# A change to a kernel

A Trainium2 kernel in Tile. Each change is traced through the code before it is run; then its result is given, and at the end why.

## The inputs

From the reference program:

~~~python
D_MODEL = 1024
BATCH = 1
SEQ = 256
DEPTH = 2
DEC_BATCH = 8
DEC_SEQ = 4
PAST_LEN = 2048
PAGE_SIZE = 128
HEAD_DIM = 128
DN_HEADS = 4
DN_DK = HEAD_DIM
DN_DV = HEAD_DIM
DN_QKV = 2 * DN_HEADS * DN_DK + DN_HEADS * DN_DV
CONV_W = 4
RET_HEADS = 4
RET_DK = HEAD_DIM
RET_DV = HEAD_DIM
RET_WIDTH = RET_HEADS * RET_DV
ROPE_BASE = 10000.0
ML_HEADS = 4
ML_DK = HEAD_DIM
ML_DV = HEAD_DIM
ML_WIDTH = ML_HEADS * ML_DV
D_FF = 4 * D_MODEL
CHUNK = 64
DEEPNORM_ALPHA = (2 * DEPTH) ** 0.25
DEEPNORM_BETA = (8 * DEPTH) ** -0.25
LN_EPS = 1e-5
RMS_EPS = 1e-6
PROJ_SIZES = (DN_QKV, DN_HEADS * DN_DV, DN_HEADS, DN_HEADS,
              RET_HEADS * RET_DK, RET_HEADS * RET_DK, RET_WIDTH, RET_WIDTH,
              ML_HEADS * ML_DK, ML_HEADS * ML_DK, ML_WIDTH, ML_WIDTH, ML_HEADS, ML_HEADS,
              3 * D_MODEL)
PROJ_WIDTH = sum(PROJ_SIZES)
kernel_name = 'hybrid_deltanet_retention_mlstm_step'
~~~

The reference program's inputs, by name, type and shape:

~~~text
x_prompt: float32 [1, 256, 1024]
x_sample: float32 [8, 4, 1024]
state_dn_conv: float32 [2, 8, 3, 1536]
state_dn_S: float32 [2, 8, 4, 128, 128]
state_ret_R: float32 [2, 8, 4, 128, 128]
state_ml_C: float32 [2, 8, 4, 128, 128]
state_ml_n: float32 [2, 8, 4, 128]
state_ml_m: float32 [2, 8, 4]
w_in: float32 [2, 1024, 9232]
dn_conv_w: float32 [2, 4, 1536]
dn_A_log: float32 [2, 4]
dn_dt_bias: float32 [2, 4]
dn_norm_w: float32 [2, 128]
ml_i_bias: float32 [2, 4]
ml_f_bias: float32 [2, 4]
ml_norm_w: float32 [2, 512]
w_br_a: float32 [2, 512, 1024]
w_br_b: float32 [2, 512, 1024]
w_br_c: float32 [2, 512, 1024]
w_out: float32 [2, 1024, 1024]
ln1_g: float32 [2, 1024]
ln1_b: float32 [2, 1024]
w_ff1: float32 [2, 1024, 4096]
w_ff2: float32 [2, 4096, 1024]
ln2_g: float32 [2, 1024]
ln2_b: float32 [2, 1024]
~~~

## The kernel

This version passes the check below. Parts that the changes do not touch are left out, as marked.

~~~python
import math
from contextlib import ExitStack
import numpy as np
import concourse.bass as bass
import concourse.tile as tile
from concourse import mybir
from concourse._compat import with_exitstack
F32 = mybir.dt.float32
F32R = mybir.dt.float32r
BF16 = mybir.dt.bfloat16
I32 = mybir.dt.int32
AF = mybir.ActivationFunctionType
ALU = mybir.AluOpType
AX = mybir.AxisListType
PSUM = bass.MemoryType.PSUM
DRAM = bass.MemoryType.DRAM
P = 128
D = 1024
T = 288
TP = 256
NB = 8
NS = 4
H = 4
L = 2
DFF = 4096
ALPHA = (2 * L) ** 0.25
LN_EPS = 1e-5
RMS_EPS = 1e-6
PAST = 2048
BIG = 1e30
SEG = {}
# ... lines 32 to 37 left out
CVW = 315
SB0 = 259
CONST = {}
_W = 0
# ... lines 42 to 46 left out
CONST_W = _W
def host_consts():
    c = np.zeros((P, CONST_W), np.float32)
    def put(n, a):
        o, s = CONST[n]
        c[:, o:o + s] = a
# ... lines 53 to 55 left out
    pos = np.concatenate([np.arange(TP), np.tile(PAST + np.arange(NS), NB)]).astype(np.float32)
    ang = (pos[:, None] * inv[None, :]).astype(np.float32).astype(np.float64)
    cs, sn = np.cos(ang).T, np.sin(ang).T
# ... lines 59 to 73 left out
    same = (hh[:, None] == hh[None, :]) & (bb[:, None] == bb[None, :])
# ... lines 75 to 123 left out
    return c, m.reshape(P, -1), sel, lgam, np.eye(P, dtype=np.float32), np.tile(np.eye(16, dtype=np.float32).reshape(1, 256), (72, 1))
def const_arrays():
    c, m, sel, _, eye, eye16 = host_consts()
    return {"c_f32": c, "c_msk": m, "c_sel": sel, "c_id": eye, "c_eye": eye16}
@with_exitstack
def tile_trunk(ctx, tc, a, dbg=None, nlayers=L):
    nc = tc.nc
    GAM4 = host_consts()[3]
    V, S, G, PE, SP = nc.vector, nc.scalar, nc.gpsimd, nc.tensor, nc.sync
    def pool(name, bufs, **k):
        return ctx.enter_context(tc.tile_pool(name=name, bufs=bufs, **k))
    cp = pool("cp", 1)
    wp = pool("wp", 3)
    xp = pool("xp", 1)
    bp = pool("bp", 16)
    sp = pool("sp", 3)
    rp = pool("rp", 9)
    hp = pool("hp", 5)
    kp = pool("kp", 1)
    pmm = pool("pmm", 3, space=PSUM)
# ... lines 144 to 146 left out
    def nm(s):
        cnt[0] += 1
        return f"{s}_{cnt[0]}"
    def B(name, dt=F32):
        return bp.tile([P, 1260], dt, tag="B", name=nm(name))
    def u9(tl):
        return tl[:, :1152].rearrange("p (u s) -> p u s", s=P)
    def h4(tl):
        return tl[:, :1152].rearrange("p (h t) -> p h t", t=T)
    def HT(name, dt=F32):
        return hp.tile([P, 512], dt, tag="H", name=nm(name))
    def R(name, dt=F32):
        return rp.tile([P, T], dt, tag="R", name=nm(name))
    def PX(name):
        return pmx.tile([P, 512], F32, tag="px", name=nm(name))
    def PM(name):
        return pmm.tile([P, 512], F32, tag="pm", name=nm(name))
    def K(name, *shape, dt=F32, bufs=None):
        kw = {} if bufs is None else {"bufs": bufs}
        return kp.tile([P] + list(shape), dt, tag=name, name=nm(name), **kw)
    def D_(name, ap):
        if dbg is not None:
            dbg(name, ap)
    ident = cp.tile([P, P], F32, name="ident")
# ... lines 171 to 179 left out
    cst = cp.tile([P, CONST_W], F32, name="cst")
    def C(n):
        o, s_ = CONST[n]
        return cst[:, o:o + s_]
    msk = cp.tile([P, 7, P], BF16, name="msk")
    sel = cp.tile([P, 8], F32R, name="sel")
    ones = cp.tile([P, P], F32, name="ones")
    V.memset(ones, 1.0 / 128.0)
    RB = cp.tile([P, T], F32R, name="RB")
    G.memset(RB.bitcast(F32), 0.0)
    vec = cp.tile([P, L, 112], F32, name="vec")
    gbias = cp.tile([P, L, 2], F32, name="gbias")
    G.memset(gbias, 0.0)
    mrow = cp.tile([P, L, NB], F32, name="mrow")
    G.memset(mrow, 0.0)
    VOFF = {}
    def load_consts():
        S.dma_start(cst, a["c_f32"])
        G.dma_start(msk, a["c_msk"].rearrange("p (m s) -> p m s", s=P))
        selr = K("selr", 8)
        S.dma_start(selr, a["c_sel"])
        V.tensor_copy(sel, selr)
    def load_vecs(l):
        st = HT(f"vst{l}")
# ... lines 204 to 218 left out
        ps = PX("vps")
        PE.transpose(ps[:, :r], st[:r, 0:P], ident[:r, :r])
        V.tensor_copy(vec[:, l, :r], ps[:, :r])
    def VEC(l, n_, i):
        return vec[:, l, VOFF[n_] + i:VOFF[n_] + i + 1]
    def split(dst_h, dst_l, src, scale=None):
        if scale is None:
            S.copy(dst_h, src)
            V.tensor_tensor(dst_l, src, dst_h.bitcast(F32), op=ALU.subtract)
        else:
            S.activation(dst_h, src, AF.Copy, scale=scale)
            V.scalar_tensor_tensor(dst_l, src, scale, dst_h.bitcast(F32), op0=ALU.mult, op1=ALU.subtract)
    def stream(W, r0, KT, c0, ncols):
        CW = 2048 // KT
        SW = 1024 // KT
        for c in range(c0, c0 + ncols, CW):
            raw = wp.tile([P, KT, CW], F32, tag="wr", name=nm("wr"))
            SP.dma_start(raw, W[r0:r0 + KT * P, c:c + CW].rearrange("(k p) c -> p k c", p=P))
            for s_ in range(0, CW, SW):
                hi = wp.tile([P, KT, SW], F32R, tag="wh", name=nm("wh"), bufs=2)
                lo = wp.tile([P, KT, SW], F32R, tag="wl", name=nm("wl"), bufs=2)
# ... lines 240 to 243 left out
    def mm3(ps, hi, lo, xh, xl, start=True, stop=True):
        KT = len(xh)
        for k in range(KT):
            PE.matmul(ps, hi[:, k, :], xh[k], start=start and k == 0, stop=False)
            PE.matmul(ps, hi[:, k, :], xl[k], start=False, stop=False)
            PE.matmul(ps, lo[:, k, :], xh[k], start=False, stop=stop and k == KT - 1)
    def rsqrt(out, x, shape):
        f = (lambda n_: R(n_) if shape[0] == T else K(n_, *shape))
        y, t_ = f("rsy"), f("rst")
        V.tensor_scalar(y.bitcast(I32), x.bitcast(I32), 1, None, op0=ALU.logical_shift_right)
        V.tensor_scalar(y.bitcast(I32), y.bitcast(I32), -1, 0x5F1FFFF9, op0=ALU.mult, op1=ALU.add)
        V.tensor_tensor(t_, y, y, op=ALU.mult)
        V.tensor_tensor(t_, t_, x, op=ALU.mult)
        V.tensor_scalar(t_, t_, -0.703952253, 0.703952253 * 2.38924456, op0=ALU.mult, op1=ALU.add)
        V.tensor_tensor(y, y, t_, op=ALU.mult)
        V.tensor_tensor(t_, y, y, op=ALU.mult)
        V.tensor_tensor(t_, t_, x, op=ALU.mult)
        u_ = f("rsu")
        V.tensor_scalar(u_, t_, 0.375, -1.25, op0=ALU.mult, op1=ALU.add)
        V.tensor_tensor(u_, u_, t_, op=ALU.mult)
        V.scalar_tensor_tensor(out, u_, 1.875, y, op0=ALU.add, op1=ALU.mult)
    def bc(col, n):
        return col.unsqueeze(2).to_broadcast([col.shape[0], col.shape[1], n])
    def bcm(m, n):
        return m.unsqueeze(1).to_broadcast([P, n, m.shape[1]])
    GRP = ((0, 4), (4, 8), (8, 9))
    def transpose9(src_p, src_s, evac):
        for g, (u0, u1) in enumerate(GRP):
            ps = PX("tp")
            for u in range(u0, u1):
                src = src_p(u // 4, u % 4) if u < 8 else src_s
                PE.transpose(ps[:, (u - u0) * P:(u - u0 + 1) * P], src, ident)
            evac(u0, u1, ps[:, :(u1 - u0) * P].rearrange("p (u s) -> p u s", s=P))
    def sumsq(dst, src9):
        sq = u9(B("sq"))
        S.activation(sq, src9, AF.Square)
        V.tensor_reduce(dst, sq, axis=AX.X, op=ALU.add)
    XF = xp.tile([P, 8, T], F32, tag="XF", name=nm("XF"))
    XH = xp.tile([P, 8, T], F32R, tag="XH", name=nm("XH"))
    XL = xp.tile([P, 8, T], F32R, tag="XL", name=nm("XL"))
    for f in range(8):
        ps = PX("xps")
# ... lines 286 to 294 left out
    for l in range(nlayers):
# ... lines 296 to 298 left out
        def proj(seg, n, fn):
            for j, hi, lo in stream(w_in, 0, 8, SEG[seg], n):
                ps = PM("pj")
                mm3(ps[:, :T], hi, lo, xh, xl)
                fn(j, ps[:, :T])
# ... lines 304 to 306 left out
        gwh = wp.tile([P, 8, P], F32R, tag="wh", name=nm("gwh"), bufs=2)
        gwl = wp.tile([P, 8, P], F32R, tag="wl", name=nm("gwl"), bufs=2)
# ... lines 309 to 312 left out
        ps = PM("gt")
        mm3(ps[:, :T], gwh, gwl, xh, xl)
        GT = R("GT")
# ... lines 316 to 325 left out
        U = R("U")
        V.tensor_scalar(U, GT, C("sgn"), None, op0=ALU.mult)
        E_ = R("E")
        S.activation(E_, U, AF.Abs)
        S.activation(E_, E_, AF.Exp, scale=-1.0)
        den = R("den")
        V.tensor_scalar(den, E_, 2.0, None, op0=ALU.add)
        V.reciprocal(den, den)
        V.tensor_tensor(E_, E_, den, op=ALU.mult)
        s2 = den
        V.tensor_tensor(s2, E_, E_, op=ALU.mult)
# ... lines 337 to 340 left out
        V.scalar_tensor_tensor(pl, pl, 1.0, E_, op0=ALU.add, op1=ALU.mult)
        V.tensor_scalar(U, U, 0.0, None, op0=ALU.max)
        V.scalar_tensor_tensor(U, pl, 2.0, U, op0=ALU.mult, op1=ALU.add)
        V.tensor_scalar(U, U, sc, None, op0=ALU.mult)
        CS = R("CS")
        V.tensor_tensor_scan(CS, C("rm"), U, 0.0, op0=ALU.mult, op1=ALU.add)
        Fr, gc = CS[32:36], CS[64:68]
        IT = R("IT")
# ... lines 349 to 360 left out
        LB = R("LB")
        def s84(ap):
            return ap[:, TP:T].rearrange("p (b t) -> p b t", t=NS)
# ... lines 364 to 392 left out
        ps = PX("dec")
        PE.matmul(ps[:, :64], ones, dr.rearrange("p i b h -> p (i b h)"), start=True, stop=True)
        DEC = K("DEC", 2, 32)
        V.tensor_scalar(DEC.rearrange("p i x -> p (i x)"), ps[:, :64], 128.0, None, op0=ALU.mult)
        COL = K("COL", 8, 9)
        ps = PX("colp")
# ... lines 399 to 405 left out
        ps = PX("cols")
# ... lines 407 to 413 left out
        EC = K("EC", 6, 9)
        S.activation(EC, COL[:, 2:8, :], AF.Exp)
        beta, acol, gcol = COL[:, 0, :], COL[:, 1, :], COL[:, 2, :]
        egc, emm, egl, ekw, ews = EC[:, 0, :], EC[:, 1, :], EC[:, 3, :], EC[:, 4, :], EC[:, 5, :]
        cd = K("cd", 3, 9)
        ngc, hb, be = cd[:, 0, :], cd[:, 1, :], cd[:, 2, :]
        V.tensor_scalar(ngc, gcol, -1.0, None, op0=ALU.mult)
        V.tensor_scalar(hb, beta, 0.5, None, op0=ALU.mult)
        V.tensor_tensor(be, beta, egc, op=ALU.mult)
        D_(f"COL{l}", COL)
        D_(f"EC{l}", EC)
        conv = {}
        def conv_group(gi, seg):
            CV = B("CV")
# ... lines 428 to 436 left out
            def ev(j, ps):
                S.copy(cv[:, j, 3:SB0], ps[:, :TP])
                S.copy(cvs[:, j, :, 3:7], ps[:, TP:T].rearrange("p (b t) -> p b t", t=NS))
            proj(seg, 512, ev)
            ncv = K("ncv", 4, 27)
# ... lines 442 to 444 left out
            for j in range(4):
                PE.transpose(ps[:27, j * P:(j + 1) * P], ncv[:, j, :], ident)
            nco = HT("nco")
            S.copy(nco[:27, :], ps[:27, :])
            G.dma_start(a["p_dn_conv"][l, 0][:, gi * 512:(gi + 1) * 512], nco[0:3, :])
            G.dma_start(a["s_dn_conv"][l].rearrange("b j c -> (b j) c")[:, gi * 512:(gi + 1) * 512], nco[3:27, :])
            CO = B("CO")
            co = CO[:, :4 * CVW].rearrange("p (h w) -> p h w", w=CVW)
            n = CVW - 3
            V.memset(co[:, :, n:CVW], 0.0)
            for j in range(4):
                S.activation(co[:, j, :n], cv[:, j, 0:n], AF.Copy, scale=VEC(l, "dn_conv_w", gi * 4 + j))
                for w in range(1, 4):
                    V.scalar_tensor_tensor(co[:, j, :n], cv[:, j, w:w + n], VEC(l, "dn_conv_w", 12 * w + gi * 4 + j),
                                           co[:, j, :n], op0=ALU.mult, op1=ALU.add)
            S.activation(CV, CO, AF.Tanh, scale=0.5)
            V.scalar_tensor_tensor(CO, CV, 1.0, CO, op0=ALU.add, op1=ALU.mult)
            cs_ = K(f"cs{gi}", H, NB, NS, bufs=1)
            S.copy(cs_, co[:, :, SB0:SB0 + 56].rearrange("p h (b w) -> p h b w", w=7)[:, :, :, 0:NS])
            conv[seg] = (co, cs_.rearrange("p h b t -> p (h b t)"))
        ssqk = K("ssqk", 2, 9)
        conv_group(1, "dk")
        conv_group(2, "dv")
        conv_group(0, "dq")
        co, cs_ = conv["dk"]
        KR = u9(B("KR"))
        transpose9(lambda c, h: co[:, h, c * P:(c + 1) * P], cs_, lambda u0, u1, ps: S.copy(KR[:, u0:u1], ps))
        sumsq(ssqk[:, 1], KR)
        rqk = K("rqk", 2, 9)
        V.tensor_scalar(ssqk[:, 1], ssqk[:, 1], 4.0 * RMS_EPS, None, op0=ALU.add)
        rsqrt(rqk[:, 1], ssqk[:, 1], [9])
        KH = KR
        V.tensor_tensor(KH, KR, bc(rqk[:, 1], P), op=ALU.mult)
        KT_ = u9(B("KT"))
        transpose9(lambda c, h: KH[:, c * 4 + h], KH[:, 8], lambda u0, u1, ps: S.copy(KT_[:, u0:u1], ps))
        D_(f"KH{l}", KH)
        def rowmask(base, m, c, fresh_mask=True):
            ps = PX("rm")
            if m is not None:
                PE.matmul(ps, msk[:, 0, :], bcm(msk[:, m, :], 4), start=True, stop=False)
            for h in range(H):
                PE.matmul(ps[:, h * P:(h + 1) * P], sel[:, base + h:base + h + 1].to_broadcast([P, P]), RB[:, c * P:(c + 1) * P],
                          start=m is None and h == 0, stop=h == 3)
            return ps.rearrange("p (h t) -> p h t", t=P)
        def rowmask_s(base, m):
            ps = PX("rms")
            PE.matmul(ps[:, :P], msk[:, 0, :], msk[:, m, :], start=True, stop=False)
            for h in range(H):
                PE.matmul(ps[:, 32 * h:32 * h + 32], sel[:, base + h:base + h + 1].to_broadcast([P, P]), RB[:, TP:T], start=False, stop=h == 3)
            return ps[:, :P]
        E2, E1 = u9(B("E2")), u9(B("E1"))
        egl1 = K("egl1", H)
        for c in range(2):
            ps = rowmask(0, 1, c)
            for h in range(H):
                S.activation(E2[:, 4 * c + h], ps[:, h, :], AF.Exp, bias=ngc[:, 4 * c + h:4 * c + h + 1])
            if c == 1:
                S.activation(egl1, ps[:, :, P - 1], AF.Exp)
            ps = rowmask(0, 2, c)
            for h in range(H):
                S.activation(E1[:, 4 * c + h], ps[:, h, :], AF.Exp, bias=gcol[:, 4 * c + h:4 * c + h + 1], scale=-1.0)
        ps = rowmask_s(0, 4)
        S.activation(E2[:, 8], ps, AF.Exp, bias=ngc[:, 8:9])
        ps = rowmask_s(0, 5)
        S.activation(E1[:, 8], ps, AF.Exp, bias=gcol[:, 8:9], scale=-1.0)
        G.tensor_tensor(E1, E1, bc(beta, P), op=ALU.mult)
        MM = E1
        for u0, u1 in GRP:
            ps = PX("G")
            for u in range(u0, u1):
                PE.matmul(ps[:, (u - u0) * P:(u - u0 + 1) * P], KT_[:, u], KT_[:, u], start=True, stop=True)
            V.tensor_tensor(MM[:, u0:u1], E1[:, u0:u1], ps[:, :(u1 - u0) * P].rearrange("p (u s) -> p u s", s=P),
                            op=ALU.mult)
        D_(f"M{l}", MM)
        md = dp.tile([P, 9, P], F32, tag=f"md{l}", name=f"md{l}")
        qd = dp.tile([8, 16, 9, 16], F32, tag=f"qd{l}", name=f"qd{l}")
        SP.dma_start(md, MM)
        MC = R("MC")[:, :256].rearrange("p (i j) -> p i j", j=16)
        XC = R("XC")[:, :256].rearrange("p (i j) -> p i j", j=16)
        SP.dma_start(XC[:72].rearrange("p i j -> p (i j)"), a["c_eye"])
        for b in range(8):
            SP.dma_start(MC[9 * b:9 * b + 9], md[16 * b:16 * b + 16, :, 16 * b:16 * b + 16].rearrange("i u j -> u i j"))
        TC = R("TC")
        for j in range(15):
            n = 15 - j
            tv = TC[:72, :n * (j + 1)].rearrange("p (i j) -> p i j", j=j + 1)
            V.tensor_tensor(tv, MC[:72, j + 1:16, j:j + 1].to_broadcast([72, n, j + 1]),
                            XC[:72, j:j + 1, 0:j + 1].to_broadcast([72, n, j + 1]), op=ALU.mult)
            V.tensor_tensor(XC[:72, j + 1:16, 0:j + 1], XC[:72, j + 1:16, 0:j + 1], tv, op=ALU.subtract)
        for b in range(8):
            SP.dma_start(qd[b].rearrange("i u j -> u i j"), XC[9 * b:9 * b + 9])
        qc = R("qc")[:, :144].rearrange("p (u j) -> p u j", j=16)
        SP.dma_start(qc, qd.rearrange("b i u j -> (b i) u j"))
        QL = u9(B("QL"))
        G.tensor_tensor(QL.rearrange("p u (k j) -> p u k j", j=16), qc.unsqueeze(2).to_broadcast([P, 9, 8, 16]),
                        C("cm16").rearrange("p (k j) -> p k j", j=16).unsqueeze(1).to_broadcast([P, 9, 8, 16]),
                        op=ALU.mult)
        Q16 = u9(B("Q16"))
        V.transpose(Q16, QL)
        E32 = B("E32")[:, :1024].rearrange("p (u s) -> p u s", s=P)
        G.tensor_tensor(E32, MM[:, :8], bcm(C("m32"), 8), op=ALU.mult)
        E128 = MM
        G.tensor_tensor(E128[:, :8], MM[:, :8], bcm(C("m128"), 8), op=ALU.mult)
        def mm4(name, lhs, rhs, u0=0, u1=4):
            ps = PX(name)
            for u in range(u0, u1):
                PE.matmul(ps[:, (u - u0) * P:(u - u0 + 1) * P], lhs(u), rhs(u), start=True, stop=True)
            return ps[:, :(u1 - u0) * P].rearrange("p (u s) -> p u s", s=P)
        Wt = E32
        for c in range(2):
            u0, u1 = 4 * c, 4 * c + 4
            ps = mm4("W", lambda u: E32[:, u], lambda u: Q16[:, u], u0, u1)
            S.copy(Wt[:, u0:u1], ps)
            ps = mm4("Q32", lambda u: QL[:, u], lambda u: Wt[:, u], u0, u1)
            V.tensor_tensor(Q16[:, u0:u1], Q16[:, u0:u1], ps, op=ALU.subtract)
        NT = E32
        for c in range(2):
            u0, u1 = 4 * c, 4 * c + 4
            ps = mm4("NT", lambda u: E128[:, u], lambda u: Q16[:, u], u0, u1)
            S.copy(NT[:, u0:u1], ps)
        co_v, cs_v = conv["dv"]
        R9 = u9(B("R9"))
        transpose9(lambda c, h: co_v[:, h, c * P:(c + 1) * P], cs_v,
                   lambda u0, u1, ps: V.tensor_tensor(R9[:, u0:u1], ps, bc(hb[:, u0:u1], P), op=ALU.mult))
        co_q, cs_q = conv["dq"]
        QS = u9(B("QS"))
        transpose9(lambda c, h: co_q[:, h, c * P:(c + 1) * P], cs_q,
                   lambda u0, u1, ps: S.activation(QS[:, u0:u1], ps, AF.Square))
        V.tensor_reduce(ssqk[:, 0], QS, axis=AX.X, op=ALU.add)
        V.tensor_scalar(ssqk[:, 0], ssqk[:, 0], 4.0 * RMS_EPS, None, op0=ALU.add)
        rsqrt(rqk[:, 0], ssqk[:, 0], [9])
        V.tensor_scalar(rqk[:, 0], rqk[:, 0], float(P) ** -0.5, None, op0=ALU.mult)
        for c in range(2):
            ps = mm4("KQ", lambda u: KT_[:, u], lambda u: co_q[:, u % 4, c * P:(c + 1) * P], 4 * c, 4 * c + 4)
            V.tensor_tensor(E2[:, 4 * c:4 * c + 4], E2[:, 4 * c:4 * c + 4], ps, op=ALU.mult)
        ps = PX("KQs")
        PE.matmul(ps[:, :P], KT_[:, 8], cs_q, start=True, stop=True)
        V.tensor_tensor(E2[:, 8], E2[:, 8], ps[:, :P], op=ALU.mult)
        PT = E2
        KP = KH
        G.tensor_tensor(KP, KH, bc(egl, P), op=ALU.mult)
        OT = u9(B("OT"))
        def solve(c, R0):
            u0, u1 = 4 * c, 4 * c + 4
            ps = mm4("V0", lambda u: Q16[:, u], lambda u: R0[:, u - u0], u0, u1)
            V0 = HT("V0").rearrange("p (u s) -> p u s", s=P)
            S.copy(V0, ps)
            X = V0
            for it in range(3):
                ps = mm4("X", lambda u: NT[:, u], lambda u: X[:, u - u0], u0, u1)
                Xn = HT("X").rearrange("p (u s) -> p u s", s=P)
                V.tensor_tensor(Xn, V0, ps, op=ALU.subtract)
                X = Xn
            return X
        X0 = solve(0, R9[:, 0:4])
        ps = mm4("S1", lambda u: KP[:, u], lambda u: X0[:, u])
        S1 = HT("S1").rearrange("p (u s) -> p u s", s=P)
        S.copy(S1, ps)
        ps = mm4("O0", lambda u: PT[:, u], lambda u: X0[:, u])
        S.copy(OT[:, 0:4], ps)
        ps = mm4("kS", lambda u: KT_[:, 4 + u], lambda u: S1[:, u])
        tmp = HT("tmp").rearrange("p (u s) -> p u s", s=P)
        V.tensor_tensor(tmp, ps, bc(be[:, 4:8], P), op=ALU.mult)
        V.tensor_tensor(R9[:, 4:8], R9[:, 4:8], tmp, op=ALU.subtract)
        ps = mm4("qS", lambda u: co_q[:, u, P:TP], lambda u: S1[:, u])
        qs_ = HT("qs").rearrange("p (u s) -> p u s", s=P)
        V.tensor_tensor(qs_, ps, bc(egc[:, 4:8], P), op=ALU.mult)
        X1 = solve(1, R9[:, 4:8])
        ps = mm4("O1", lambda u: PT[:, 4 + u], lambda u: X1[:, u])
        V.tensor_tensor(OT[:, 4:8], qs_, ps, op=ALU.add)
        ps = mm4("S2", lambda u: KP[:, 4 + u], lambda u: X1[:, u])
        S2 = HT("S2").rearrange("p (u s) -> p u s", s=P)
        for h in range(H):
            V.scalar_tensor_tensor(S2[:, h], S1[:, h], egl1[:, h:h + 1], ps[:, h], op0=ALU.mult, op1=ALU.add)
        G.dma_start(a["p_dn_S"][l, 0].rearrange("h k v -> k h v"), S2)
        def qmask(qs_ap):
            m_ = B("qm")[:, :1024].rearrange("p (h b t) -> p h b t", h=H, b=NB)
            q4 = qs_ap.rearrange("p (h t) -> p h t", h=H)
            for h in range(H):
                G.tensor_tensor(m_[:, h], q4[:, h:h + 1, :].to_broadcast([P, NB, 32]),
                                C("ohr").rearrange("p (b t) -> p b t", b=NB), op=ALU.mult)
            return m_
        def load_state(name, q):
            t_ = sp.tile([P, 8, P], F32, tag="S", name=nm("S"))
            SP.dma_start(t_, a[name][l][2 * q:2 * q + 2].rearrange("b h k v -> k (b h) v"))
            return t_
        def cross(ps, qm, st, q, w=P):
            for i in range(8):
                b, h = 2 * q + i // 4, i % 4
                PE.matmul(ps[32 * h:32 * h + 32, :w], qm[:, h, b, :], st[:, i, :] if w == P else st(b, h),
                          start=b == 0, stop=b == NB - 1, tile_position=(0, 32 * h))
        def vexp(v):
            vh = K("vh", P, dt=F32R)
            vl = K("vl", P, dt=F32R)
            split(vh, vl, v)
            r_ = []
            for x_ in (vh, vl):
                m_ = B("vx", F32R)[:, :1024].rearrange("p (b v) -> p b v", b=NB)
                G.tensor_tensor(m_, x_.bitcast(F32).unsqueeze(1).to_broadcast([P, NB, P]), bc(C("ohc"), P), op=ALU.mult)
                r_.append(m_)
            return r_
        def kexp(k_):
            kh = K("vh", P, dt=F32R)
            kl = K("vl", P, dt=F32R)
            split(kh, kl, k_)
            r_ = []
            for x_ in (kh, kl):
                m_ = HT("kx", F32R).rearrange("p (h k) -> p h k", h=H)
                G.tensor_tensor(m_, x_.bitcast(F32).unsqueeze(1).to_broadcast([P, H, P]), bc(C("ohh"), P), op=ALU.mult)
                r_.append(m_)
            return r_
        def update(st, q, kx, vx, dec, out):
            if not isinstance(dec, list):
                G.tensor_tensor(st, st, bc(dec[:, 8 * q:8 * q + 8], P), op=ALU.mult)
            s4 = st.rearrange("p (b h) v -> p b h v", h=H)
            for hh in range(2):
                ps = PX("up")
                for h in (2 * hh, 2 * hh + 1):
                    o_ = ps[:, (h % 2) * TP:(h % 2) * TP + TP]
                    for i, (k_, v_) in enumerate(((0, 0), (1, 0), (0, 1))):
                        PE.matmul(o_, kx[k_][:, h, :], vx[v_][:, 2 * q:2 * q + 2, :], start=i == 0, stop=i == 2)
                pv = ps.rearrange("p (h b v) -> p b h v", b=2, v=P)
                for h in (2 * hh, 2 * hh + 1):
                    if isinstance(dec, list):
                        V.scalar_tensor_tensor(s4[:, :, h, :], s4[:, :, h, :], dec[h], pv[:, :, h % 2, :],
                                               op0=ALU.mult, op1=ALU.add)
                if not isinstance(dec, list):
                    hs = s4[:, :, 2 * hh:2 * hh + 2, :]
                    V.tensor_tensor(hs, hs, pv, op=ALU.add)
            G.dma_start(out[2 * q:2 * q + 2].rearrange("b h k v -> k (b h) v"), st)
        km = qmask(KT_[:, 8])
        qm = qmask(cs_q)
        psk, psq = PX("kSs"), PX("qSs")
        for q in range(4):
            st = load_state("state_dn_S", q)
            cross(psk, km, st, q)
            cross(psq, qm, st, q)
        ps = psk
        t1 = K("smp", P, bufs=3)
        V.tensor_scalar(t1, ps[:, :P], be[:, 8:9], None, op0=ALU.mult)
        V.tensor_tensor(R9[:, 8], R9[:, 8], t1, op=ALU.subtract)
        t2 = K("smp", P, bufs=3)
        S.activation(t2, psq[:, :P], AF.Copy, scale=egc[:, 8:9])
        ps = PX("Xs")
        PE.matmul(ps[:, :P], Q16[:, 8], R9[:, 8], start=True, stop=True)
        Xs = K("smp", P, bufs=3)
        S.copy(Xs, ps[:, :P])
        ps = PX("Os")
        PE.matmul(ps[:, :P], PT[:, 8], Xs, start=True, stop=True)
        V.tensor_tensor(OT[:, 8], t2, ps[:, :P], op=ALU.add)
        vx, kx = vexp(Xs), kexp(KP[:, 8, :])
        for q in range(4):
            st = load_state("state_dn_S", q)
            update(st, q, kx, vx, DEC[:, 0], a["s_dn_S"][l])
        D_(f"OT{l}", OT)
        OBs = []
        def finish(OT, sig, gate, w):
            ss = K("fss", 9)
            sumsq(ss, OT)
            if sig is not None:
                V.tensor_tensor(ss, ss, sig, op=ALU.mult)
                V.tensor_tensor(ss, ss, sig, op=ALU.mult)
            V.tensor_scalar(ss, ss, 1.0 / P, RMS_EPS, op0=ALU.mult, op1=ALU.add)
            r_ = K("fr", 9)
            rsqrt(r_, ss, [9])
            if sig is not None:
                V.tensor_tensor(r_, r_, sig, op=ALU.mult)
            V.tensor_scalar(r_, r_, 0.5, None, op0=ALU.mult)
            G.tensor_tensor(OT, OT, bc(r_, P), op=ALU.mult)
            OB = gate
            def ev(u0, u1, ps):
                if u0 < 8:
                    t0 = (u0 // 4) * P
                    o_, g_ = OB[:, :, t0:t0 + P], gate[:, :, t0:t0 + P]
                    p_ = ps
                else:
                    o_, g_ = OB[:, :, TP:T], gate[:, :, TP:T]
                    p_ = ps.rearrange("p u (h t) -> p (u h) t", t=32)
                if w is not None:
                    V.scalar_tensor_tensor(o_, p_, w, g_, op0=ALU.mult, op1=ALU.mult)
                else:
                    V.tensor_tensor(o_, p_, g_, op=ALU.mult)
            transpose9(lambda c, h: OT[:, c * 4 + h], OT[:, 8], ev)
            OBs.append(OB)
        def silu_gate(seg):
            ZG = h4(B("ZG"))
            def ev(j, ps):
                S.activation(ZG[:, j, :], ps, AF.Tanh, scale=0.5)
                V.scalar_tensor_tensor(ZG[:, j, :], ZG[:, j, :], 1.0, ps, op0=ALU.add, op1=ALU.mult)
            proj(seg, 512, ev)
            return ZG
        zg = silu_gate("z")
        finish(OT, rqk[:, 0], zg, VEC(l, "dn_norm_w", 0))
        def tproj(seg, scale=None):
            X_ = h4(B(seg))
            def ev(j, ps):
                if scale is None:
                    S.copy(X_[:, j, :], ps)
                else:
                    S.activation(X_[:, j, :], ps, AF.Copy, scale=scale)
            proj(seg, 512, ev)
            return X_
        def sample_of(X_, name):
            s_ = K(name, H, 32, bufs=1)
            V.tensor_copy(s_, X_[:, :, TP:T])
            return s_.rearrange("p h t -> p (h t)")
        def rotary(seg):
            X_ = tproj(seg)
            Y_ = h4(B("rot"))
            SP.dma_start(Y_[0:64], X_[64:128])
            SP.dma_start(Y_[64:128], X_[0:64])
            V.tensor_tensor(X_, X_, bcm(C("cos"), 4), op=ALU.mult)
            G.tensor_tensor(Y_, Y_, bcm(C("sin"), 4), op=ALU.mult)
            V.tensor_tensor(X_, X_, Y_, op=ALU.add)
            return X_
        rq = rotary("rq")
        rqs = sample_of(rq, "cs0")
        rk = rotary("rk")
        rks = sample_of(rk, "cs1")
        RK = u9(B("RK"))
        transpose9(lambda c, h: rk[:, h, c * P:(c + 1) * P], rks,
                   lambda u0, u1, ps: V.tensor_tensor(RK[:, u0:u1], ps, bc(C("kdec")[:, u0:u1], P), op=ALU.mult))
        def blocks3(kt, ks, qt, qs, evac):
            for i, (s_, t_) in enumerate(((0, 0), (1, 1), (0, 1))):
                evac(i, mm4("sc", lambda u: kt[:, u, s_ * P:(s_ + 1) * P], lambda u: qt[:, u, t_ * P:(t_ + 1) * P]))
            ps = PX("scs")
            PE.matmul(ps[:, :P], ks, qs, start=True, stop=True)
            evac(3, ps[:, :P].unsqueeze(1))
        RP = [HT("RP").rearrange("p (u s) -> p u s", s=P) for _ in range(3)] + [K("RPs", 1, P)]
# ... lines 774 to 778 left out
        RV = u9(B("RV"))
        transpose9(lambda c, h: rv[:, h, c * P:(c + 1) * P], rvs, lambda u0, u1, ps: S.copy(RV[:, u0:u1], ps))
        OR = u9(B("OR"))
        ps = mm4("o0", lambda u: RP[0][:, u], lambda u: RV[:, u])
        S.copy(OR[:, 0:4], ps)
        ps = PX("o1")
        for h in range(H):
            PE.matmul(ps[:, h * P:(h + 1) * P], RP[2][:, h], RV[:, h], start=True, stop=False)
            PE.matmul(ps[:, h * P:(h + 1) * P], RP[1][:, h], RV[:, 4 + h], start=False, stop=True)
        S.copy(OR[:, 4:8], ps.rearrange("p (u s) -> p u s", s=P))
        ps = PX("R2")
        for h in range(H):
            for c in range(2):
                PE.matmul(ps[:, h * P:(h + 1) * P], RK[:, 4 * c + h], RV[:, 4 * c + h], start=c == 0, stop=c == 1)
        ro = HT("ro").rearrange("p (u s) -> p u s", s=P)
        S.copy(ro, ps.rearrange("p (u s) -> p u s", s=P))
        G.dma_start(a["p_ret_R"][l, 0].rearrange("h k v -> k h v"), ro)
        qm = qmask(rqs)
        vx, kx = vexp(RV[:, 8]), kexp(RK[:, 8])
        ps = PX("rcr")
        for q in range(4):
            st = load_state("state_ret_R", q)
            cross(ps, qm, st, q)
            update(st, q, kx, vx, GAM4, a["s_ret_R"][l])
        t2 = K("smp", P, bufs=3)
        S.activation(t2, ps[:, :P], AF.Copy, scale=C("qdec"))
        ps = PX("ros")
        PE.matmul(ps[:, :P], RP[3][:, 0], RV[:, 8], start=True, stop=True)
        V.tensor_tensor(OR[:, 8], t2, ps[:, :P], op=ALU.add)
        D_(f"OR{l}", OR)
        gg = silu_gate("rg")
        finish(OR, None, gg, None)
        mq = tproj("mq")
        mqs = sample_of(mq, "cs0")
        mk = tproj("mk", scale=float(P) ** -0.5)
        mks = sample_of(mk, "cs1")
        MK = u9(B("MK"))
        transpose9(lambda c, h: mk[:, h, c * P:(c + 1) * P], mks,
                   lambda u0, u1, ps: V.tensor_tensor(MK[:, u0:u1], ps, bc(ekw[:, u0:u1], P), op=ALU.mult))
        MP = [HT("MP").rearrange("p (u s) -> p u s", s=P) for _ in range(3)] + [K("MPs", 1, P)]
        for i, (s_, t_, m) in enumerate(((0, 0, 3), (1, 1, 3), (0, 1, None))):
            ps = rowmask(4, m, t_)
            for h in range(H):
                S.activation(MP[i][:, h], ps[:, h], AF.Exp, bias=acol[:, 4 * s_ + h:4 * s_ + h + 1], scale=-1.0)
        ps = rowmask_s(4, 6)
        S.activation(MP[3][:, 0], ps, AF.Exp, bias=acol[:, 8:9], scale=-1.0)
        blocks3(mk, mks, mq, mqs, lambda i, ps: V.tensor_tensor(MP[i], MP[i], ps, op=ALU.mult))
        mv = tproj("mv")
        mvs = sample_of(mv, "cs2")
        MV = u9(B("MV"))
        transpose9(lambda c, h: mv[:, h, c * P:(c + 1) * P], mvs, lambda u0, u1, ps: S.copy(MV[:, u0:u1], ps))
        OM = u9(B("OM"))
        dn = K("dn", 9)
        one1 = ones[:, 0:1]
        psd = PX("den")
        ps = mm4("m0", lambda u: MP[0][:, u], lambda u: MV[:, u])
        S.copy(OM[:, 0:4], ps)
        ps = PX("m1")
# ... lines 837 to 845 left out
        ps = PX("C2")
# ... lines 847 to 874 left out
        qm = qmask(mqs)
        vx, kx = vexp(MV[:, 8]), kexp(MK[:, 8])
        ps = PX("mcr")
# ... lines 878 to 881 left out
        t2 = K("smp", P, bufs=3)
        S.activation(t2, ps[:, :P], AF.Copy, scale=ews[:, 8:9])
        psq = PX("qn")
        for q in range(4):
            cross(psq, qm, lambda b, h: n0[:, b * 4 + h:b * 4 + h + 1], q, w=1)
        t3 = K("t3", 1)
        V.tensor_scalar(t3, psq[:, 0:1], ews[:, 8:9], None, op0=ALU.mult)
        ps = PX("mos")
        PE.matmul(ps[:, :P], MP[3][:, 0], MV[:, 8], start=True, stop=True)
        V.tensor_tensor(OM[:, 8], t2, ps[:, :P], op=ALU.add)
        PE.matmul(psd[:, 8:9], MP[3][:, 0], one1, start=True, stop=True)
        V.tensor_scalar(dn, psd[:, 0:9], 128.0, None, op0=ALU.mult)
        V.tensor_tensor(dn[:, 8:9], dn[:, 8:9], t3, op=ALU.add)
        S.activation(dn, dn, AF.Abs)
        V.tensor_tensor(dn, dn, emm, op=ALU.max)
        V.reciprocal(dn, dn)
        D_(f"OM{l}", OM)
        D_(f"dn{l}", dn)
        MG = h4(B("mgate"))
        def ev_mo(j, ps):
            S.activation(MG[:, j, :], ps, AF.Tanh, scale=0.5)
            V.tensor_scalar(MG[:, j, :], MG[:, j, :], 1.0, VEC(l, "ml_norm_w", j), op0=ALU.add, op1=ALU.mult)
        proj("mo", 512, ev_mo)
        finish(OM, dn, MG, None)
        MG_ = [h4(B("mg")) for _ in range(2)]
        for bi, wn in enumerate(("w_br_a", "w_br_b", "w_br_c")):
            OH, OL = h4(B("OH", F32R)), h4(B("OL", F32R))
            split(OH, OL, OBs[bi])
            TG = [h4(B("tg")) for _ in range(2)]
            for j, hi, lo in stream(w_in, 0, 8, SEG["g"] + bi * D, D):
                ps = PM("pg")
                mm3(ps[:, :T], hi, lo, xh, xl)
                S.activation(TG[j // 4][:, j % 4, :], ps[:, :T], AF.Tanh, scale=0.5)
            for j, hi, lo in stream(a[wn][l], 0, 4, 0, D):
                ps = PM("br")
                mm3(ps[:, :T], hi, lo, [OH[:, k, :] for k in range(4)], [OL[:, k, :] for k in range(4)])
                gt = TG[j // 4][:, j % 4, :]
                mg = MG_[j // 4][:, j % 4, :]
                if bi == 0:
                    V.scalar_tensor_tensor(mg, gt, 1.0, ps[:, :T], op0=ALU.add, op1=ALU.mult)
                else:
                    V.scalar_tensor_tensor(gt, gt, 1.0, ps[:, :T], op0=ALU.add, op1=ALU.mult)
                    G.tensor_tensor(mg, mg, gt, op=ALU.add)
        MH = [h4(B("mh", F32R)) for _ in range(2)]
        ML_ = [h4(B("ml", F32R)) for _ in range(2)]
# ... lines 927 to 929 left out
        def layer_norm(tiles, gname, bname, last=False):
# ... lines 931 to 962 left out
            nXF = xp.tile([P, 8, T], F32, tag="XF", name=nm("XF"))
            nXH = None if last else xp.tile([P, 8, T], F32R, tag="XH", name=nm("XH"))
            nXL = None if last else xp.tile([P, 8, T], F32R, tag="XL", name=nm("XL"))
# ... lines 966 to 972 left out
            XF, XH, XL = nXF, nXH, nXL
        def out_tiles():
            mh = [MH[k // 4][:, k % 4, :] for k in range(8)]
            ml = [ML_[k // 4][:, k % 4, :] for k in range(8)]
            for j, hi, lo in stream(a["w_out"][l], 0, 8, 0, D):
                ps = PM("wo")
                mm3(ps[:, :T], hi, lo, mh, ml)
                base = R("ab")
                S.activation(base, XF[:, j, :], AF.Copy, scale=ALPHA)
                yield j, base, YO[j // 4][:, j % 4, :], ps[:, :T]
        YO = [h4(B("yo")) for _ in range(2)]
# ... lines 984 to 987 left out
        AC = [h4(B("ac")) for _ in range(2)]
        def ff_tiles():
            for half in range(2):
                FH = [h4(B("fh", F32R)) for _ in range(4)]
                FL = [h4(B("fl", F32R)) for _ in range(4)]
# ... lines 993 to 1024 left out
_INS = ['x_prompt', 'x_sample', 'state_dn_conv', 'state_dn_S', 'state_ret_R', 'state_ml_C', 'state_ml_n', 'state_ml_m',
        'w_in', 'dn_conv_w', 'dn_A_log', 'dn_dt_bias', 'dn_norm_w', 'ml_i_bias', 'ml_f_bias', 'ml_norm_w',
        'w_br_a', 'w_br_b', 'w_br_c', 'w_out', 'ln1_g', 'ln1_b', 'w_ff1', 'w_ff2', 'ln2_g', 'ln2_b']
_OUTS = [('y_prompt', (1, 256, 1024)), ('y_sample', (8, 4, 1024)),
# ... lines 1029 to 1032 left out
def kernel(**inputs):
# ... lines 1034 to 1039 left out
    for n, v in arrays.items():
        a[n] = nc.dram_tensor(n, v.shape, mybir.dt.from_np(v.dtype), kind="ExternalInput").ap()
    for n, shape in _OUTS:
        a[n] = nc.dram_tensor(n, shape, F32, kind="ExternalOutput").ap()
# ... lines 1044 to 1048 left out
~~~

## The check

Each version is built for the chip and then run in the instruction-level simulator with its race detector on. The run must end, and the outputs must be finite and agree with the reference within bounds. A version can fail by a data race, a semaphore race, a deadlock, NaN or inf, wrong values, a read of memory that it has not written, or a refusal by the build. The simulator fills memory that was never written with NaN and refuses most reads of bytes that still belong to an earlier tile. Tile gives a tile its slot at its first write; tiles of one tag take their slots in the order in which the code first writes them, while other ready work may be reordered; a deadlock over slots is found when the kernel is built.

## Change 1, to the kernel above

~~~diff
--- before.py
+++ after.py
@@ -478,6 +478,23 @@
         KT_ = u9(B("KT"))
         transpose9(lambda c, h: KH[:, c * 4 + h], KH[:, 8], lambda u0, u1, ps: S.copy(KT_[:, u0:u1], ps))
         D_(f"KH{l}", KH)
+        co_v, cs_v = conv["dv"]
+        R9 = u9(B("R9"))
+        transpose9(lambda c, h: co_v[:, h, c * P:(c + 1) * P], cs_v,
+                   lambda u0, u1, ps: V.tensor_tensor(R9[:, u0:u1], ps, bc(hb[:, u0:u1], P), op=ALU.mult))
+        co_q, cs_q = conv["dq"]
+        QS = u9(B("QS"))
+        transpose9(lambda c, h: co_q[:, h, c * P:(c + 1) * P], cs_q,
+                   lambda u0, u1, ps: S.activation(QS[:, u0:u1], ps, AF.Square))
+        V.tensor_reduce(ssqk[:, 0], QS, axis=AX.X, op=ALU.add)
+        V.tensor_scalar(ssqk[:, 0], ssqk[:, 0], 4.0 * RMS_EPS, None, op0=ALU.add)
+        rsqrt(rqk[:, 0], ssqk[:, 0], [9])
+        V.tensor_scalar(rqk[:, 0], rqk[:, 0], float(P) ** -0.5, None, op0=ALU.mult)
+        def mm4(name, lhs, rhs, u0=0, u1=4):
+            ps = PX(name)
+            for u in range(u0, u1):
+                PE.matmul(ps[:, (u - u0) * P:(u - u0 + 1) * P], lhs(u), rhs(u), start=True, stop=True)
+            return ps[:, :(u1 - u0) * P].rearrange("p (u s) -> p u s", s=P)
         def rowmask(base, m, c, fresh_mask=True):
             ps = PX("rm")
             if m is not None:
@@ -516,6 +533,15 @@
             V.tensor_tensor(MM[:, u0:u1], E1[:, u0:u1], ps[:, :(u1 - u0) * P].rearrange("p (u s) -> p u s", s=P),
                             op=ALU.mult)
         D_(f"M{l}", MM)
+        for c in range(2):
+            ps = mm4("KQ", lambda u: KT_[:, u], lambda u: co_q[:, u % 4, c * P:(c + 1) * P], 4 * c, 4 * c + 4)
+            V.tensor_tensor(E2[:, 4 * c:4 * c + 4], E2[:, 4 * c:4 * c + 4], ps, op=ALU.mult)
+        ps = PX("KQs")
+        PE.matmul(ps[:, :P], KT_[:, 8], cs_q, start=True, stop=True)
+        V.tensor_tensor(E2[:, 8], E2[:, 8], ps[:, :P], op=ALU.mult)
+        PT = E2
+        KP = KH
+        G.tensor_tensor(KP, KH, bc(egl, P), op=ALU.mult)
         md = dp.tile([P, 9, P], F32, tag=f"md{l}", name=f"md{l}")
         qd = dp.tile([8, 16, 9, 16], F32, tag=f"qd{l}", name=f"qd{l}")
         SP.dma_start(md, MM)
@@ -535,88 +561,6 @@
             SP.dma_start(qd[b].rearrange("i u j -> u i j"), XC[9 * b:9 * b + 9])
         qc = R("qc")[:, :144].rearrange("p (u j) -> p u j", j=16)
         SP.dma_start(qc, qd.rearrange("b i u j -> (b i) u j"))
-        QL = u9(B("QL"))
-        G.tensor_tensor(QL.rearrange("p u (k j) -> p u k j", j=16), qc.unsqueeze(2).to_broadcast([P, 9, 8, 16]),
-                        C("cm16").rearrange("p (k j) -> p k j", j=16).unsqueeze(1).to_broadcast([P, 9, 8, 16]),
-                        op=ALU.mult)
-        Q16 = u9(B("Q16"))
-        V.transpose(Q16, QL)
-        E32 = B("E32")[:, :1024].rearrange("p (u s) -> p u s", s=P)
-        G.tensor_tensor(E32, MM[:, :8], bcm(C("m32"), 8), op=ALU.mult)
-        E128 = MM
-        G.tensor_tensor(E128[:, :8], MM[:, :8], bcm(C("m128"), 8), op=ALU.mult)
-        def mm4(name, lhs, rhs, u0=0, u1=4):
-            ps = PX(name)
-            for u in range(u0, u1):
-                PE.matmul(ps[:, (u - u0) * P:(u - u0 + 1) * P], lhs(u), rhs(u), start=True, stop=True)
-            return ps[:, :(u1 - u0) * P].rearrange("p (u s) -> p u s", s=P)
-        Wt = E32
-        for c in range(2):
-            u0, u1 = 4 * c, 4 * c + 4
-            ps = mm4("W", lambda u: E32[:, u], lambda u: Q16[:, u], u0, u1)
-            S.copy(Wt[:, u0:u1], ps)
-            ps = mm4("Q32", lambda u: QL[:, u], lambda u: Wt[:, u], u0, u1)
-            V.tensor_tensor(Q16[:, u0:u1], Q16[:, u0:u1], ps, op=ALU.subtract)
-        NT = E32
-        for c in range(2):
-            u0, u1 = 4 * c, 4 * c + 4
-            ps = mm4("NT", lambda u: E128[:, u], lambda u: Q16[:, u], u0, u1)
-            S.copy(NT[:, u0:u1], ps)
-        co_v, cs_v = conv["dv"]
-        R9 = u9(B("R9"))
-        transpose9(lambda c, h: co_v[:, h, c * P:(c + 1) * P], cs_v,
-                   lambda u0, u1, ps: V.tensor_tensor(R9[:, u0:u1], ps, bc(hb[:, u0:u1], P), op=ALU.mult))
-        co_q, cs_q = conv["dq"]
-        QS = u9(B("QS"))
-        transpose9(lambda c, h: co_q[:, h, c * P:(c + 1) * P], cs_q,
-                   lambda u0, u1, ps: S.activation(QS[:, u0:u1], ps, AF.Square))
-        V.tensor_reduce(ssqk[:, 0], QS, axis=AX.X, op=ALU.add)
-        V.tensor_scalar(ssqk[:, 0], ssqk[:, 0], 4.0 * RMS_EPS, None, op0=ALU.add)
-        rsqrt(rqk[:, 0], ssqk[:, 0], [9])
-        V.tensor_scalar(rqk[:, 0], rqk[:, 0], float(P) ** -0.5, None, op0=ALU.mult)
-        for c in range(2):
-            ps = mm4("KQ", lambda u: KT_[:, u], lambda u: co_q[:, u % 4, c * P:(c + 1) * P], 4 * c, 4 * c + 4)
-            V.tensor_tensor(E2[:, 4 * c:4 * c + 4], E2[:, 4 * c:4 * c + 4], ps, op=ALU.mult)
-        ps = PX("KQs")
-        PE.matmul(ps[:, :P], KT_[:, 8], cs_q, start=True, stop=True)
-        V.tensor_tensor(E2[:, 8], E2[:, 8], ps[:, :P], op=ALU.mult)
-        PT = E2
-        KP = KH
-        G.tensor_tensor(KP, KH, bc(egl, P), op=ALU.mult)
-        OT = u9(B("OT"))
-        def solve(c, R0):
-            u0, u1 = 4 * c, 4 * c + 4
-            ps = mm4("V0", lambda u: Q16[:, u], lambda u: R0[:, u - u0], u0, u1)
-            V0 = HT("V0").rearrange("p (u s) -> p u s", s=P)
-            S.copy(V0, ps)
-            X = V0
-            for it in range(3):
-                ps = mm4("X", lambda u: NT[:, u], lambda u: X[:, u - u0], u0, u1)
-                Xn = HT("X").rearrange("p (u s) -> p u s", s=P)
-                V.tensor_tensor(Xn, V0, ps, op=ALU.subtract)
-                X = Xn
-            return X
-        X0 = solve(0, R9[:, 0:4])
-        ps = mm4("S1", lambda u: KP[:, u], lambda u: X0[:, u])
-        S1 = HT("S1").rearrange("p (u s) -> p u s", s=P)
-        S.copy(S1, ps)
-        ps = mm4("O0", lambda u: PT[:, u], lambda u: X0[:, u])
-        S.copy(OT[:, 0:4], ps)
-        ps = mm4("kS", lambda u: KT_[:, 4 + u], lambda u: S1[:, u])
-        tmp = HT("tmp").rearrange("p (u s) -> p u s", s=P)
-        V.tensor_tensor(tmp, ps, bc(be[:, 4:8], P), op=ALU.mult)
-        V.tensor_tensor(R9[:, 4:8], R9[:, 4:8], tmp, op=ALU.subtract)
-        ps = mm4("qS", lambda u: co_q[:, u, P:TP], lambda u: S1[:, u])
-        qs_ = HT("qs").rearrange("p (u s) -> p u s", s=P)
-        V.tensor_tensor(qs_, ps, bc(egc[:, 4:8], P), op=ALU.mult)
-        X1 = solve(1, R9[:, 4:8])
-        ps = mm4("O1", lambda u: PT[:, 4 + u], lambda u: X1[:, u])
-        V.tensor_tensor(OT[:, 4:8], qs_, ps, op=ALU.add)
-        ps = mm4("S2", lambda u: KP[:, 4 + u], lambda u: X1[:, u])
-        S2 = HT("S2").rearrange("p (u s) -> p u s", s=P)
-        for h in range(H):
-            V.scalar_tensor_tensor(S2[:, h], S1[:, h], egl1[:, h:h + 1], ps[:, h], op0=ALU.mult, op1=ALU.add)
-        G.dma_start(a["p_dn_S"][l, 0].rearrange("h k v -> k h v"), S2)
         def qmask(qs_ap):
             m_ = B("qm")[:, :1024].rearrange("p (h b t) -> p h b t", h=H, b=NB)
             q4 = qs_ap.rearrange("p (h t) -> p h t", h=H)
@@ -672,33 +616,8 @@
                     hs = s4[:, :, 2 * hh:2 * hh + 2, :]
                     V.tensor_tensor(hs, hs, pv, op=ALU.add)
             G.dma_start(out[2 * q:2 * q + 2].rearrange("b h k v -> k (b h) v"), st)
-        km = qmask(KT_[:, 8])
-        qm = qmask(cs_q)
-        psk, psq = PX("kSs"), PX("qSs")
-        for q in range(4):
-            st = load_state("state_dn_S", q)
-            cross(psk, km, st, q)
-            cross(psq, qm, st, q)
-        ps = psk
-        t1 = K("smp", P, bufs=3)
-        V.tensor_scalar(t1, ps[:, :P], be[:, 8:9], None, op0=ALU.mult)
-        V.tensor_tensor(R9[:, 8], R9[:, 8], t1, op=ALU.subtract)
-        t2 = K("smp", P, bufs=3)
-        S.activation(t2, psq[:, :P], AF.Copy, scale=egc[:, 8:9])
-        ps = PX("Xs")
-        PE.matmul(ps[:, :P], Q16[:, 8], R9[:, 8], start=True, stop=True)
-        Xs = K("smp", P, bufs=3)
-        S.copy(Xs, ps[:, :P])
-        ps = PX("Os")
-        PE.matmul(ps[:, :P], PT[:, 8], Xs, start=True, stop=True)
-        V.tensor_tensor(OT[:, 8], t2, ps[:, :P], op=ALU.add)
-        vx, kx = vexp(Xs), kexp(KP[:, 8, :])
-        for q in range(4):
-            st = load_state("state_dn_S", q)
-            update(st, q, kx, vx, DEC[:, 0], a["s_dn_S"][l])
-        D_(f"OT{l}", OT)
-        OBs = []
-        def finish(OT, sig, gate, w):
+        OBs = [None] * 3
+        def finish(OT, sig, gate, w, bi):
             ss = K("fss", 9)
             sumsq(ss, OT)
             if sig is not None:
@@ -725,7 +644,7 @@
                 else:
                     V.tensor_tensor(o_, p_, g_, op=ALU.mult)
             transpose9(lambda c, h: OT[:, c * 4 + h], OT[:, 8], ev)
-            OBs.append(OB)
+            OBs[bi] = OB
         def silu_gate(seg):
             ZG = h4(B("ZG"))
             def ev(j, ps):
@@ -733,8 +652,6 @@
                 V.scalar_tensor_tensor(ZG[:, j, :], ZG[:, j, :], 1.0, ps, op0=ALU.add, op1=ALU.mult)
             proj(seg, 512, ev)
             return ZG
-        zg = silu_gate("z")
-        finish(OT, rqk[:, 0], zg, VEC(l, "dn_norm_w", 0))
         def tproj(seg, scale=None):
             X_ = h4(B(seg))
             def ev(j, ps):
@@ -807,7 +724,64 @@
         V.tensor_tensor(OR[:, 8], t2, ps[:, :P], op=ALU.add)
         D_(f"OR{l}", OR)
         gg = silu_gate("rg")
-        finish(OR, None, gg, None)
+        finish(OR, None, gg, None, 1)
+        QL = u9(B("QL"))
+        G.tensor_tensor(QL.rearrange("p u (k j) -> p u k j", j=16), qc.unsqueeze(2).to_broadcast([P, 9, 8, 16]),
+                        C("cm16").rearrange("p (k j) -> p k j", j=16).unsqueeze(1).to_broadcast([P, 9, 8, 16]),
+                        op=ALU.mult)
+        Q16 = u9(B("Q16"))
+        V.transpose(Q16, QL)
+        E32 = B("E32")[:, :1024].rearrange("p (u s) -> p u s", s=P)
+        G.tensor_tensor(E32, MM[:, :8], bcm(C("m32"), 8), op=ALU.mult)
+        E128 = MM
+        G.tensor_tensor(E128[:, :8], MM[:, :8], bcm(C("m128"), 8), op=ALU.mult)
+        Wt = E32
+        for c in range(2):
+            u0, u1 = 4 * c, 4 * c + 4
+            ps = mm4("W", lambda u: E32[:, u], lambda u: Q16[:, u], u0, u1)
+            S.copy(Wt[:, u0:u1], ps)
+            ps = mm4("Q32", lambda u: QL[:, u], lambda u: Wt[:, u], u0, u1)
+            V.tensor_tensor(Q16[:, u0:u1], Q16[:, u0:u1], ps, op=ALU.subtract)
+        NT = E32
+        for c in range(2):
+            u0, u1 = 4 * c, 4 * c + 4
+            ps = mm4("NT", lambda u: E128[:, u], lambda u: Q16[:, u], u0, u1)
+            S.copy(NT[:, u0:u1], ps)
+        def solve(c, R0):
+            u0, u1 = 4 * c, 4 * c + 4
+            ps = mm4("V0", lambda u: Q16[:, u], lambda u: R0[:, u - u0], u0, u1)
+            V0 = HT("V0").rearrange("p (u s) -> p u s", s=P)
+            S.copy(V0, ps)
+            X = V0
+            for it in range(3):
+                ps = mm4("X", lambda u: NT[:, u], lambda u: X[:, u - u0], u0, u1)
+                Xn = HT("X").rearrange("p (u s) -> p u s", s=P)
+                V.tensor_tensor(Xn, V0, ps, op=ALU.subtract)
+                X = Xn
+            return X
+        OT = u9(B("OT"))
+        X0 = solve(0, R9[:, 0:4])
+        ps = mm4("S1", lambda u: KP[:, u], lambda u: X0[:, u])
+        S1 = HT("S1").rearrange("p (u s) -> p u s", s=P)
+        S.copy(S1, ps)
+        ps = mm4("O0", lambda u: PT[:, u], lambda u: X0[:, u])
+        S.copy(OT[:, 0:4], ps)
+        ps = mm4("kS", lambda u: KT_[:, 4 + u], lambda u: S1[:, u])
+        tmp = HT("tmp").rearrange("p (u s) -> p u s", s=P)
+        V.tensor_tensor(tmp, ps, bc(be[:, 4:8], P), op=ALU.mult)
+        V.tensor_tensor(R9[:, 4:8], R9[:, 4:8], tmp, op=ALU.subtract)
+        ps = mm4("qS", lambda u: co_q[:, u, P:TP], lambda u: S1[:, u])
+        qs_ = HT("qs").rearrange("p (u s) -> p u s", s=P)
+        V.tensor_tensor(qs_, ps, bc(egc[:, 4:8], P), op=ALU.mult)
+        X1 = solve(1, R9[:, 4:8])
+        ps = mm4("O1", lambda u: PT[:, 4 + u], lambda u: X1[:, u])
+        V.tensor_tensor(OT[:, 4:8], qs_, ps, op=ALU.add)
+        ps = mm4("S2", lambda u: KP[:, 4 + u], lambda u: X1[:, u])
+        S2 = HT("S2").rearrange("p (u s) -> p u s", s=P)
+        for h in range(H):
+            V.scalar_tensor_tensor(S2[:, h], S1[:, h], egl1[:, h:h + 1], ps[:, h], op0=ALU.mult, op1=ALU.add)
+        G.dma_start(a["p_dn_S"][l, 0].rearrange("h k v -> k h v"), S2)
+        zg = silu_gate("z")
         mq = tproj("mq")
         mqs = sample_of(mq, "cs0")
         mk = tproj("mk", scale=float(P) ** -0.5)
@@ -902,7 +876,33 @@
             S.activation(MG[:, j, :], ps, AF.Tanh, scale=0.5)
             V.tensor_scalar(MG[:, j, :], MG[:, j, :], 1.0, VEC(l, "ml_norm_w", j), op0=ALU.add, op1=ALU.mult)
         proj("mo", 512, ev_mo)
-        finish(OM, dn, MG, None)
+        finish(OM, dn, MG, None, 2)
+        km = qmask(KT_[:, 8])
+        qm = qmask(cs_q)
+        psk, psq = PX("kSs"), PX("qSs")
+        for q in range(4):
+            st = load_state("state_dn_S", q)
+            cross(psk, km, st, q)
+            cross(psq, qm, st, q)
+        ps = psk
+        t1 = K("smp", P, bufs=3)
+        V.tensor_scalar(t1, ps[:, :P], be[:, 8:9], None, op0=ALU.mult)
+        V.tensor_tensor(R9[:, 8], R9[:, 8], t1, op=ALU.subtract)
+        t2 = K("smp", P, bufs=3)
+        S.activation(t2, psq[:, :P], AF.Copy, scale=egc[:, 8:9])
+        ps = PX("Xs")
+        PE.matmul(ps[:, :P], Q16[:, 8], R9[:, 8], start=True, stop=True)
+        Xs = K("smp", P, bufs=3)
+        S.copy(Xs, ps[:, :P])
+        ps = PX("Os")
+        PE.matmul(ps[:, :P], PT[:, 8], Xs, start=True, stop=True)
+        V.tensor_tensor(OT[:, 8], t2, ps[:, :P], op=ALU.add)
+        vx, kx = vexp(Xs), kexp(KP[:, 8, :])
+        for q in range(4):
+            st = load_state("state_dn_S", q)
+            update(st, q, kx, vx, DEC[:, 0], a["s_dn_S"][l])
+        D_(f"OT{l}", OT)
+        finish(OT, rqk[:, 0], zg, VEC(l, "dn_norm_w", 0), 0)
         MG_ = [h4(B("mg")) for _ in range(2)]
         for bi, wn in enumerate(("w_br_a", "w_br_b", "w_br_c")):
             OH, OL = h4(B("OH", F32R)), h4(B("OL", F32R))
~~~

### Trace

1. Hunks, in order.
 - After `KT_`: the `R9` build from `conv["dv"]`, the `QS`/`rqk[:, 0]` work and `mm4` move up; tags B, px, rsy/rst/rsu.
 - After `MM`: the KQ products into `E2` and the `KP` scaling move up.
 - After `qc`: QL, Q16, E32, NT, `solve` and the prompt-state block are taken out.
 - After `update`: the sample block (`km`, `qm = qmask(cs_q)`, `cross`, `update`) is taken out; `OBs = [None] * 3` and `finish` gains `bi`.
 - After `silu_gate`: `zg` and the first `finish` are taken out.
 - After the retention `finish`: the solve block and `zg` come back.
 - After the mLSTM `finish`: the sample block and `finish(..., 0)` come back.

2. First hunk: is each operand ready? `hb` is column 1 of `cd`, written before `conv_group`. `conv["dv"]` and `conv["dq"]` are filled by the three calls above. `rqk` is made earlier and `ssqk[:, 0]` is written by the reduce. Each `transpose9` group opens one px tile and evacuates it. No new name is read before its definition.

3. Second hunk: does scaling `KH` in place as `KP` come too soon? `KH` was last read by the `KT_` transposes and `D_`; the G multiply follows them in code, and Tile tracks the write after read. `E2` is complete at the two `rowmask` loops and the `rowmask_s` line, all above. `MM` goes to `md` unchanged. This closes.

4. Branch order: `finish` writes `OBs[1]` for retention, `OBs[2]` for mLSTM, `OBs[0]` for delta. The branch loop reads `OBs[bi]` after all three calls. The order of the list is right, and no index stays None.

5. B slots, 16 in all. Across retention, co_q, `KP`, `KT_`, `E2`, `MM` and `R9` stay live, 6 slots. In mLSTM the delta tiles are `KP`, `KT_`, `PT`, `R9`, `Q16`, `OT`, `zg` and co_q's slot is free after `qS`; with `gg` that is 8. With `mq`, `mk`, `MK`, `mv`, `MV`, `OM` at the widest printed point the sum is 14, and `mq`, `mk` are done before `qm` and the `vx` pair arrive. Part of mLSTM is left out, so the count there is not exact, but the printed tiles fit.

6. Small tags with one buffer: who else uses the tags of the tiles whose reads moved late? `conv_group` makes `cs_ = K(f"cs{gi}", H, NB, NS, bufs=1)`. The calls give dk the tag `cs1`, dv `cs2`, dq `cs0`. `sample_of` makes `K(name, H, 32, bufs=1)`, and retention calls `sample_of(rq, "cs0")`, `sample_of(rk, "cs1")`. `K` passes `tag=name`, so `cs_q` and `rqs` share one slot of 128 floats per partition.

7. Last reads. `cs1` (dk): last read is the KR transpose, early. `cs2` (dv): last read is the R9 transpose, now earlier than before. `cs0` (dq): the QS transpose and `KQs` are early, but `qm = qmask(cs_q)` now stands after `finish(OM, dn, MG, None, 2)`, far below `rqs = sample_of(rq, "cs0")`. Before the change it stood above it.

8. Can the scheduler lift that `qmask(cs_q)` above `rqs`? Its only other operand is the constant `ohr`, so its data would be ready. Its output is `m_ = B("qm")`, tag B, and tiles of one tag are first written in code order. Ahead of it in that order stands the `B("qm")` of `qmask(rqs)`, whose first write `G.tensor_tensor(m_[:, h], q4[...])` reads `rqs`.

9. The waits close on themselves. `V.tensor_copy(s_, X_[:, :, TP:T])` for `rqs` is the first write of the second `cs0` tile, so it needs `cs_q` released. The release depends on every reader of `cs_q`, the late `qmask(cs_q)` included. That mask needs its B slot after the B tile of `qmask(rqs)`, which needs `rqs`. With one buffer no slot can break this, in layer 0 already. `mqs` on the same tag would add a third tile behind it.

10. Remaining places. `qc` holds one of nine R slots through retention, where the printed code takes no R tile. H tiles: `RP` holds three of five and ends at `o1`, before `ro` and `kx`; `S1` and `qs_` come afterwards. px tiles `psk` and `psq` are opened after the mLSTM uses. No pool is enlarged and no new buffer is added, so space is not the issue.

11. The fault in step 9 holds on every schedule and depends only on the tag `cs0` and the tag order. Data order elsewhere is sound, so no value or race fault comes first. The forecast is a slot deadlock, found while the kernel is built.

Verdict before the run: it deadlocks (chance of passing: 3 in 100).

### Result

The version deadlocked.

~~~text
DeadlockException: Deadlock detected!
Tile S_249_1698 (needed by I-1699, InstDMACopy from kernel.py::573) is waiting for a slot of tag 'S' of pool 'sp' (bufs=3); all of that tag's slots are held by S_240_1611, S_243_1640, S_246_1669.
Tile nsin_1382_9576 (needed by I-9577, InstDMACopy from kernel.py::834) is waiting for a slot of tag 'nsin' of pool 'kp' (bufs=1); all of that tag's slots are held by nsin_406_2700.
Tile cs0_175_1241 (needed by I-1242, InstTensorCopy from kernel.py::666) is waiting for a slot of tag 'cs0' of pool 'kp' (bufs=1); all of that tag's slots are held by cs0_115_862.
Tile pj_268_1834 (needed by I-1835, InstMatmult from kernel.py::247) is waiting for a slot of tag 'pm' of pool 'pmm' (bufs=3); all of that tag's slots are held by pj_258_1739, pj_261_1770, pj_265_1803.
Tile wh_319_2077 (needed by I-2079, InstTensorCopy from kernel.py::240) is waiting for a slot of tag 'wh' of pool 'wp' (bufs=2); all of that tag's slots are held by wh_266_1830, wh_316_2046.
Tile wr_337_2235 (needed by I-2236, InstDMACopy from kernel.py::236) is waiting for a slot of tag 'wr' of pool 'wp' (bufs=3); all of that tag's slots are held by wr_315_2044, wr_322_2108, wr_330_2173.
If the tiles on a line above must be live at the same time, raise bufs= for their tag or give some of them another tag.
  line 1044, in kernel: with tile.TileContext(nc) as tc:
~~~

## Trying a fix

Step 9 of the trace found this fault. In the message `cs0_175_1241`, needed by I-1242, is `rqs`, and its holder `cs0_115_862` is `cs_q`. Tag `cs0` of pool `kp` has bufs=1. The retention and mLSTM query samples need a tag apart from `cs_q`.

~~~diff
--- before.py
+++ after.py
@@ -676,5 +676,5 @@
             return X_
         rq = rotary("rq")
-        rqs = sample_of(rq, "cs0")
+        rqs = sample_of(rq, "cs3")
         rk = rotary("rk")
         rks = sample_of(rk, "cs1")
@@ -784,5 +784,5 @@
         zg = silu_gate("z")
         mq = tproj("mq")
-        mqs = sample_of(mq, "cs0")
+        mqs = sample_of(mq, "cs3")
         mk = tproj("mk", scale=float(P) ** -0.5)
         mks = sample_of(mk, "cs1")
~~~

`cs_q` keeps `cs0` until the late mask, while `rqs` and then `mqs` take `cs3`, each read out before the next. The new tag costs 512 bytes per partition. In code order the printed B tiles peak at 14 of 16, at the `vx` pair of mLSTM, and the H tiles at 5 of 5 in `solve(1, ...)`, as before. What remains is the left-out mLSTM code, which may hold more B tiles, and the space total. Chance of passing: 88 in 100.

The patched version passed the check.

The run confirms that the slot deadlock is gone and that no second fault was hidden behind it; the patched version was not run on a chip. The patch cures the fault for the check: it adds no order and keeps every moved block, at 512 bytes per partition. The left-out mLSTM lines and the space total, which the forecast left open, also fitted. Another place to mend is the tag in `conv_group`. The two edits were tested only together.

## Why change 1 failed

The rule that decides the case is in the message and the stated tile order: a tag with one slot, a first write that needs the slot free, and a last read of the older tile queued behind that write. Before the change every read of `cs_q` (the QS transpose, the `KQs` matmul and the mask) stood in the code before `rqs`, so the slot could be released first.

On a chip. The build stops while the instructions are being ordered, so no program exists and nothing reaches a chip.

The trace in hindsight. Steps 6 to 9 decided it: the shared tag `cs0`, the moved read, the B order and the closed cycle hold. Recounted: both `cs0` tiles hold 128 floats per partition; the total of 14 B slots in step 5 is right for the printed code order, but the six tiles it adds to the 8 are not. `blocks3` reads `mq` and `mk` for the last time above the first write of `mv`, and `mv` is read out into `MV` before `OM`. The six are `MK`, `MV`, `OM`, `qm` and the `vx` pair. The patched version settles the open doubts of steps 5 and 10: with the same moved blocks it needs no more B, R, H or px slots than the pools have. Step 5 rested partly on left-out mLSTM lines; steps 6 to 9 rest on printed ones.

To carry over. When a block that reads an older tile is moved below other code, list every later tile of the same tag and its `bufs`, following tags built from f-strings or passed as names, and check that the moved read does not wait on the tile that needs the slot.
